# Two transformer blocks: windowed attention, convolution, routed experts, and spatial gating

A Trainium2 kernel in Tile, and a series of changes to it. Each change is traced through the code, then its result is given.

The kernel runs two transformer blocks over 512 tokens of width 1024, issuing its instructions in code order under `tc.manual_schedule()`. Most float32 products are split into high and low `F32R` parts, and `mm3` adds three matmuls for such a product. In the attention phase a loop over 16 `Block` objects computes scores, softmax, transposes and value products, while `Filler` feeds the matmuls of the query projection and of the projections around the convolution between them. Later phases run the routed experts, a 31-tap convolution fed through the `BG` list beside projection matmuls, and a final gated normalisation that stores the output. Pools with fixed slot counts hold the SBUF and PSUM tiles, and tracked accesses to each tile order the engines and the DMA queues.

## The inputs

The reference program's inputs, by name, type and shape:

~~~text
x: float32 [1, 512, 1024]
c: float32 [1, 1024]
ctx: float32 [1, 256, 1024]
c_ctx: float32 [1024]
w_mod: float32 [1, 1024, 6144]
b_mod: float32 [1, 6144]
norm1_g: float32 [1, 1024]
w_in: float32 [1, 1024, 6656]
attn_sink: float32 [1, 4, 4]
conv_w: float32 [1, 3, 1024]
w_proj_attn: float32 [1, 1024, 1024]
w_proj_conv: float32 [1, 1024, 1024]
w_out: float32 [1, 1024, 1024]
norm2_g: float32 [1, 1024]
w_router: float32 [1, 1024, 16]
w_exp_gate: float32 [1, 16, 1024, 1024]
w_exp_up: float32 [1, 16, 1024, 1024]
w_exp_down: float32 [1, 16, 1024, 1024]
final_norm_g: float32 [1024]
p_2: float32 [1, 1, 512, 256]
norm_g_2: float32 [1, 1024]
w_in_2: float32 [1, 1024, 8192]
b_in_2: float32 [1, 8192]
a_ln_g_2: float32 [1, 1024]
a_ln_b_2: float32 [1, 1024]
a_ws_2: float32 [1, 8, 128, 128]
a_bs_2: float32 [1, 8, 128]
b_conv_w_2: float32 [1, 31, 1024]
b_conv_b_2: float32 [1, 1024]
b_gn_g_2: float32 [1, 1024]
b_gn_b_2: float32 [1, 1024]
w_pa_2: float32 [1, 1024, 1024]
w_pb_2: float32 [1, 1024, 1024]
w_out_2: float32 [1, 1024, 1024]
ple_norm_g_2: float32 [1, 1024]
w_ple_gate_2: float32 [1, 1024, 1024]
w_ple_2: float32 [1, 256, 1024]
final_g_2: float32 [1024]
~~~

## The kernel

This version passes the check below. Parts that the changes do not touch are left out, as marked.

~~~python
from contextlib import ExitStack
import numpy as np
import concourse.bass as bass
import concourse.tile as tile
from concourse import mybir
from concourse._compat import with_exitstack
F32 = mybir.dt.float32
F32R = mybir.dt.float32r
BF16 = mybir.dt.bfloat16
AF = mybir.ActivationFunctionType
OP = mybir.AluOpType
PSUM = bass.MemoryType.PSUM
T, D, L, HD, NE, CAP = 512, 1024, 256, 64, 16, 64
KT = D // 128
NT = T // 128
NEG = -1e30
def _layout(*parts):
    out, off = {}, 0
    for name, n in parts:
        out[name] = slice(off, off + n)
        off += n
    out["total"] = off
    return out
CL = _layout(("ident", 128), ("sel", 2), ("tok", NT), ("iota", 64),
             ("cos", NT * HD), ("sin", NT * HD), ("mask", 896), ("cmask", 128))
def _constants():
# ... lines 27 to 44 left out
    z2 = np.zeros((128, 256), np.float32)
    c[:, CL["mask"]] = np.concatenate([z2, prev, z, nxt, z2], 1)
    c[:, CL["cmask"]] = ((q // 64) >= (k // 64))
    c[:, CL["iota"]] = np.arange(1, 65)[None]
    return c
@with_exitstack
def tile_two_blocks(ctx: ExitStack, tc: tile.TileContext, a, out):
    nc = tc.nc
    ACT, DVE, PE, POOL, SP = nc.scalar, nc.vector, nc.tensor, nc.gpsimd, nc.sync
    ctx.enter_context(tc.manual_schedule())
    cp = ctx.enter_context(tc.tile_pool(name="cp", bufs=1))
    bp = ctx.enter_context(tc.tile_pool(name="bp", bufs=11))
    wp = ctx.enter_context(tc.tile_pool(name="wp", bufs=2))
    dp = ctx.enter_context(tc.tile_pool(name="dp", bufs=1, space=bass.MemoryType.DRAM))
    def big(name, shape, dt=F32):
        return bp.tile([128] + shape, dt, name=name, tag="B")
    def flat(name):
        v = a[name]
        if len(v.shape) > 1:
            names = " ".join(f"d{i}" for i in range(len(v.shape)))
            v = v.rearrange(f"{names} -> ({names})")
        return v
    def rows(name):
        v = flat(name)
        return v.rearrange("(r p) -> r p", p=128), v.shape[0] // 128
    def brow(name, off, n):
        return bass.AP(tensor=a[name].tensor, offset=a[name].offset + off, ap=[[0, 128], [1, n]])
    kvp = ExitStack()
    pe_ = ExitStack()
    ep = pe_.enter_context(tc.tile_pool(name="ep", bufs=6))
    pa = ExitStack()
    pz = ExitStack()
    cur = {"ps": pz.enter_context(tc.tile_pool(name="psA", bufs=6, space=PSUM, reuse_waits="tile"))}
    def bank(name="pb", shape=(512,), dt=F32):
        return cur["ps"].tile([128] + list(shape), dt, name=name, tag="b")
    def bank2(name="s2"):
        return cur["ps"].tile([128, 1024], F32, name=name, tag="s2", bufs=1)
    nc0 = CL["cos"].start
    cst = cp.tile([128, nc0], F32, name="cst")
    ACT.dma_start(out=cst, in_=a["consts"][:, 0:nc0])
    def C(name):
        s = CL[name]
        return cst[:, s] if s.stop <= nc0 else cst2[:, s.start - nc0:s.stop - nc0]
    ident = C("ident")
    vc = ep.tile([16, 128], F32, name="vc", tag="vc", bufs=1)
    x_d = a["x"][0].rearrange("(t p) d -> p t d", p=128)
    xb = [big(f"x{i}", [2, D]) for i in range(2)]
    cb = big("ctx", [2, D])
    SP.dma_start(out=xb[0], in_=x_d[:, 0:2])
    for i, n in enumerate(("c", "c_ctx")):
        SP.dma_start(out=vc[8 * i:8 * i + 8], in_=rows(n)[0])
    SP.dma_start(out=xb[1], in_=x_d[:, 2:4])
    groups = [["norm1_g", "b_mod", "conv_w", "norm2_g", "b_conv_b_2", "b_gn_g_2", "b_gn_b_2",
               "final_norm_g", "norm_g_2"],
# ... lines 99 to 118 left out
    def mod_load(n):
        w = ep.tile([128, KT, 256], F32, name="wm", tag="wm")
        SP.dma_start(out=w, in_=w_mod[:, n * 256:n * 256 + 256].rearrange("(k p) n -> p k n", p=128))
        return w
    mws = {n: mod_load(n) for n in (0, 4)}
    DVE.memset(vt[3], 0.0)
    cols = [cp.tile([128, 128], F32, name=f"cols{gi}") for gi in range(4)]
    def column(name, i, n=1):
        gi, r = col[name]
        return cols[gi][:, r + i:r + i + n]
    def ctap(tap, ct):
        r = tap * 8 + ct
        gi, r = (1, used[1] + r) if r < c1 else ((2, r - c1) if r < c1 + 128 else (3, r - c1 - 128))
        return cols[gi][:, r:r + 1]
    def brows(tag, name, off=0, n=D, q=None):
        t_ = gp.tile([128, n], F32, name=tag + name, tag=tag)
        (q or POOL).dma_start(out=t_, in_=brow(name, off, n))
        return t_
    cp.tile([128, 24], F32, name="pad")
    mhalf = cp.tile([128, 1], F32, name="mhalf")
    DVE.memset(mhalf, -0.5)
    onec = cp.tile([128, 1], F32, name="onec")
    DVE.memset(onec, 1.0)
    def power(dst):
        POOL.tensor_tensor(dst, dst, mhalf.to_broadcast(list(dst.shape)), op=OP.pow)
    def rstd(dst, src, n, eps):
        DVE.tensor_scalar(dst, src, 1.0 / n, eps, op0=OP.mult, op1=OP.add)
        power(dst)
    zer = ep.tile([1, 512], BF16, name="zer", tag="zer", bufs=1)
    DVE.memset(zer, 0.0)
    def warm(n):
        p_ = bank()
        for i in range(n):
            PE.matmul(p_, zer[:, 0:128], zer, start=(i == 0), stop=(i == n - 1))
    def halves(w, *kind):
        return [(w[512 * h:512 * h + 512], 512 * n) + (kind if n and h else ()) for n in range(2) for h in range(2)]
    class Weights:
        def __init__(self, specs, allocs=None):
            self.allocs = {} if allocs is None else allocs
            self.specs, self.raw, self.parts = specs, {}, {}
            self.nd = self.ns = 0
        def load(self, upto):
            while self.nd <= min(upto, len(self.specs) - 1):
# ... lines 162 to 164 left out
                raw = wp.tile([128, k, n], F32, name="wr", tag="wr")
# ... lines 166 to 168 left out
        def begin(self):
# ... lines 170 to 181 left out
            else:
                hi = wp.tile([128] + sh, F32R, name="wh", tag="wh")
                lo = wp.tile([128] + sh, F32R, name="wl", tag="wl")
            self.parts[i] = (hi, lo)
            self.load(i + 2)
            return raw, hi, lo
        def steps(self, i, n=4, lo_engine=None):
            if i < self.ns or i >= len(self.specs):
                return []
# ... lines 191 to 202 left out
        def split(self, upto):
            while self.ns <= min(upto, len(self.specs) - 1):
                for f in self.steps(self.ns):
                    f()
        def get(self, i):
            if i not in self.parts and self.specs[i][2:] == ("raw",):
                assert self.ns == i
                self.load(i)
                self.ns += 1
                return self.raw.pop(i)
            self.split(i)
            return self.parts.pop(i)
    class Split:
        def __init__(self, name, n, alloc=None, k=KT):
# ... lines 217 to 220 left out
            self.l = [alloc(f"{name}l{i}", [self.per, n], F32R) for i in range(nb)]
        def hi(self, k, s=slice(None)):
            return self.h[k // self.per][:, k % self.per, s]
        def lo(self, k, s=slice(None)):
            return self.l[k // self.per][:, k % self.per, s]
        def put(self, k, src, s=slice(None)):
            ACT.activation(self.hi(k, s), src, AF.Copy)
            DVE.tensor_sub(self.lo(k, s), src, self.hi(k, s).bitcast(F32))
    def mm3(ps, ah, al, bh, bl, first, last):
        PE.matmul(ps, ah, bh, start=first, stop=False)
        PE.matmul(ps, ah, bl, start=False, stop=False)
        PE.matmul(ps, al, bh, start=False, stop=last)
    def gemm_ct(ps, w, m, xs, nk=KT):
        wh, wl = w
        ms = slice(m * 128, m * 128 + 128)
        for k in range(nk):
            mm3(ps, wh[:, k, ms], wl[:, k, ms], xs.hi(k), xs.lo(k), k == 0, k == nk - 1)
            yield
    def gemm_tc(ps, w, t, xs, nk=KT):
        wh, wl = w
        ts = slice(t * 128, t * 128 + 128)
# ... lines 242 to 245 left out
    def run(gen):
        for _ in gen:
            pass
    class Filler:
        def __init__(self):
            self.q, self.late, self.acc, self.steps = [], [], 0.0, 0
        def add(self, gen):
            self.q.append(gen)
        def defer(self, steps, fn):
            self.late.append([steps, fn])
        def tick(self):
# ... lines 257 to 262 left out
        def fill(self, n):
            while n > 0 and self.q:
                try:
                    next(self.q[0])
                    n -= 1
                    self.steps -= 1
                    self.tick()
                except StopIteration:
                    self.q.pop(0)
        def share(self):
            self.acc += self.steps / self.shares if self.steps > 0 else 0
            self.shares -= 1
            n = int(self.acc + 1e-6)
            self.acc -= n
            self.fill(n)
        def flush(self):
            while self.late:
                self.late.pop(0)[1]()
        def drain(self):
            self.fill(1e9)
        def run(self, gen):
            for _ in gen:
                self.tick()
    F = Filler()
    p_ = bank()
    PE.transpose(p_[:, :16], vc, ident[:16, :16])
    sT = cp.tile([128, KT, 32], F32, name="sT", tag="sT")
    DVE.memset(sT, 0.0)
    ACT.activation(sT[:, :, 0:2], p_[:, :16].rearrange("p (i k) -> p k i", i=2), AF.Silu)
    modc = cp.tile([128, 16, 2], F32, name="modc")
    modd = cp.tile([128, 16], F32, name="modd")
    def put_cols(gi, n=128):
        p_ = bank()
        PE.transpose(p_[:, :n], vt[gi][:n], ident[:n, :n])
        ACT.activation(cols[gi][:, :n], p_[:, :n], AF.Copy)
    def mod_rows(w, pool, bufs=2):
# ... lines 299 to 303 left out
        mr = pool.tile([128, 256], F32, name="mr", tag="mr", bufs=bufs)
# ... lines 305 to 313 left out
    ss = cp.tile([128, 6], F32, name="ss")
    rs = cp.tile([128, 6], F32, name="rs")
    xt = [big(f"xt{i}", [4, 512]) for i in range(2)]
    ct_ = ep.tile([128, 8, 256], F32, name="ctxT", tag="ctxT", bufs=1)
    def src6(t):
        return xb[t // 2][:, t % 2] if t < 4 else cb[:, t - 4]
# ... lines 320 to 346 left out
    W = Weights(specs)
    ci = [0]
    def nextw():
        i = ci[0]
        ci[0] += 1
        return i, W.get(i)
# ... lines 353 to 359 left out
    identr = cp.tile([128, 128], F32R, name="identr")
# ... lines 361 to 376 left out
    ga1 = cp.tile([128, 8, 2], F32, name="ga1")
    hc = Split("hc", 256)
    hx = Split("hx", 512)
    def gain1(k0):
        ks = slice(k0, k0 + 2)
        DVE.tensor_scalar(ga1[:, ks], modc[:, 8 + k0:10 + k0, :], 1.0, None, op0=OP.add)
        DVE.tensor_mul(ga1[:, ks], ga1[:, ks], column("norm1_g", k0, 2)[:, :, None].to_broadcast([128, 2, 2]))
    full = ep.tile([128, 2, 512], F32, name="full", tag="full", bufs=1)
# ... lines 385 to 393 left out
    def open_sums(banks):
        for p_ in banks:
            PE.matmul(p_, zer[:, 0:128], zer, start=True, stop=False)
        return banks
# ... lines 398 to 405 left out
    def hxs(i):
        for k in (2 * i, 2 * i + 1):
            modulated(hx, xt[k // 4][:, k % 4], k, 0)
    def hcs(i):
        for k in (2 * i, 2 * i + 1):
            modulated(hc, ct_[:, k], k, 1)
    def kvs(acc, w, i, parts):
        for k in (2 * i, 2 * i + 1):
            kv_mm(acc, w, k, parts)
# ... lines 415 to 428 left out
    cst2 = cp.tile([128, CL["cmask"].start - nc0], F32, name="cst2", tag="cst2")
    SP.dma_start(out=cst2, in_=a["consts"][:, nc0:CL["cmask"].start])
    sink = cp.tile([128, 16], F32, name="sink")
    SP.dma_start(out=sink, in_=brow("attn_sink", 0, 16))
    wr_ = cp.tile([128, KT, 16], F32, name="wr_")
# ... lines 434 to 489 left out
    kv = kvp.enter_context(tc.tile_pool(name="kv", bufs=1, reuse_waits="tile"))
    sp = pa.enter_context(tc.tile_pool(name="spA", bufs=2, reuse_waits="tile"))
    def rope(ps, t0):
        r = sp.tile([128, 2, 4, 64], F32, name="rope", tag="rope", bufs=1)
        s = sp.tile([128, 2, 4, 64], F32, name="ropes", tag="ropes", bufs=1)
        pv = ps.rearrange("p t (h d) -> p t h d", d=64)
        cs = C("cos").rearrange("p (t d) -> p t d", d=64)[:, t0:t0 + 2, None, :].to_broadcast([128, 2, 4, 64])
        DVE.tensor_mul(r, pv, cs)
        sn = C("sin").rearrange("p (t h z f) -> p t h z f", h=2, z=2, f=16)
        p5 = ps.rearrange("p t (q h z f) -> p t q h z f", h=2, z=2, f=16)
        s5 = s.rearrange("p t q (h z f) -> p t q h z f", h=2, z=2, f=16)
        for j in range(2):
            for h in range(2):
                DVE.tensor_mul(s5[:, j, :, h], p5[:, j, :, h, ::-1, :],
                               sn[:, t0 + j, None, h].to_broadcast([128, 4, 2, 16]))
        DVE.tensor_add(r, r, s)
        return r
    kT = [kv.tile([128, 2, 768], F32R, name=f"kT{g}", tag=f"kT{g}") for g in range(4)]
    V = kv.tile([128, 6, 256], F32, name="V", tag="V")
# ... lines 509 to 517 left out
    def k_T(part, kst):
        for g in range(4):
            p_ = bank("pT", (2, 2, 128), F32R)
            for j in range(2):
                for z in range(2):
                    PE.transpose(p_[:, z, j, :], kst[:, j, g, z].rearrange("p a d -> p (a d)"), identr)
            dst = kT[g][:, :, part * 256:part * 256 + 256].rearrange("p z (j q) -> p z j q", j=2)
            ACT.activation(dst, p_.bitcast(F32), AF.Copy)
# ... lines 526 to 538 left out
    sink8 = cp.tile([128, 16], F32, name="sink8")
    DVE.tensor_scalar(sink8, sink, 8.0, None, op0=OP.mult)
    oT = [big(f"oT{i}", [4, 512]) for i in range(2)]
    yT = [big(f"yT{i}", [4, 512]) for i in range(2)]
    qTs = {}
    qdone = [-1]
    lead = [5]
    def ahead(nxt, step):
        if nxt and step >= lead[0]:
            nxt.pop(0)()
    def q_group(g):
        i, w = nextw()
        nxt = W.steps(i + 1)
        qT = big("qT", [4, 512], F32R)
        qTs[g] = qT
        def q_T(tp, qst):
            for hp in range(2):
                p_ = bank("pT", (2, 2, 128), F32R)
                for hh in range(2):
                    for j in range(2):
                        PE.transpose(p_[:, hh, j, :], qst[:, j, 2 * hp + hh].rearrange("p a d -> p (a d)"), identr)
                dst = qT[:, 2 * hp:2 * hp + 2, tp * 256:tp * 256 + 256].rearrange("p i (j q) -> p i j q", j=2)
                ACT.activation(dst, p_.bitcast(F32), AF.Copy)
            if tp:
                qdone[0] = g
        for tp in range(2):
            pq = bank("pq", (2, 256))
            for j in range(2):
                for s, _ in enumerate(gemm_tc(pq[:, j], w, 2 * tp + j, hx)):
                    ahead(nxt, 8 * tp + 4 * j + s)
                    yield
            qr = rope(pq, 2 * tp)
            qst = sp.tile([128, 2, 4, 2, 64], F32R, name="qst", tag="qst", bufs=1)
            q4 = qst.rearrange("p j (u i) a d -> p (j u) (i a) d", i=2)
            q2 = qr.rearrange("p j (u i) d -> p (j u) i d", i=2)
            ACT.activation(q4[:, :, 0::3], q2, AF.Copy)
            F.defer(2, lambda q4=q4, q2=q2: DVE.tensor_sub(q4[:, :, 1:3], q2, q4[:, :, 0::3].bitcast(F32)))
            F.defer(9, lambda tp=tp, qst=qst: q_T(tp, qst))
    def ct_chunk(xs, post, hooks=None):
        i, w = nextw()
        nxt = W.steps(i + 1)
        hooks = hooks or {}
        for m in range(2):
            p_ = bank()
            for s, _ in enumerate(gemm_ct(p_, w, m, xs)):
                ahead(nxt, 8 * m + s)
                for h in hooks.get(8 * m + s, ()):
                    h()
                yield
            post(m, p_)
    WIDE = [(t, h) for h in range(2) for t in range(NT)]
    DEEP = [(0, 0), (1, 0), (0, 1), (1, 1), (2, 0), (2, 1), (3, 0), (3, 1)]
    def tc512(xs, post, order, hooks=None, cut=False, split=True):
        ws, ps = {}, {}
        hooks = hooks or {}
        nxt = []
        for u, (t, h) in enumerate(order):
            if h not in ws:
                i, ws[h] = nextw()
                assert not nxt
                nxt = W.steps(i + 1) if split or not h else []
            pieces = 2 if cut and t == NT - 1 else 1
            if t not in ps:
                ps[t] = [bank() for c in range(pieces)]
            ts = slice(t * 128, t * 128 + 128)
            for c in range(pieces):
                cs = slice(c * 256, c * 256 + 256) if pieces > 1 else slice(0, 512)
                p_ = ps[t][c][:, 0:cs.stop - cs.start]
                for kk in range(4):
                    k = 4 * h + kk
                    mm3(p_, xs.hi(k, ts), xs.lo(k, ts), ws[h][0][:, kk, cs], ws[h][1][:, kk, cs], k == 0,
                        k == KT - 1)
                    if not c:
                        if nxt and (order is WIDE or u > 0 or kk):
                            r = 2 if order is DEEP and 1 not in ws else 1
                            for f in nxt[:r]:
                                f()
                            nxt = nxt[r:]
                        for f in hooks.get(4 * u + kk, ()):
                            f()
                if h:
                    post(t, cs, p_)
    def mod_hooks(h, dst, add, after):
        w = []
        def step(k):
# ... lines 624 to 634 left out
    bmp = cp.tile([128, 32], F32, name="bmp")
# ... lines 636 to 638 left out
    def mod_columns(c, acc_):
        p_ = bank("pb", (4,))
        for j in range(4):
            cs = slice(256 * (j // 2) + j % 2, 256 * (j // 2) + 256, 2)
            PE.matmul(p_[:, j:j + 1], acc_[:, cs], onec, start=True, stop=True)
        DVE.tensor_add(modd[:, c - 24:c - 20], p_, bmp[:, c - 24:c - 20])
    def conv_posts(j):
        zt = []
        def post_u(m, p_):
            if not m:
                zt.append(sp.tile([128, 2, 514], F32, name="zs", tag="zs", bufs=1))
# ... lines 650 to 653 left out
        def post_c(m, p_):
# ... lines 655 to 659 left out
            for tap in (1, 2):
                DVE.scalar_tensor_tensor(y, zs[:, m, tap:tap + 512], column("conv_w", 8 * tap + ct), y,
                                         op0=OP.mult, op1=OP.add)
        def post_b(m, p_):
            y = yT[(2 * j + m) // 4][:, (2 * j + m) % 4]
            DVE.tensor_mul(y, p_, y)
        return post_u, post_c, post_b
    class Block:
        def __init__(self, g, b):
            self.g, self.b = g, b
            self.kb = kb = [t for t in (b - 1, b, b + 1) if 0 <= t < NT]
            self.nl = nl = len(kb) * 128
            self.n = n = nl + 256
            self.full = len(kb) == 3
            if self.full:
                self.cols = [(128, 512, 128, 256), (1024, 768, 768, 0)]
            elif not b:
                self.cols = [(0, 256, 0, 384), (1024, 1280, 1024, 384)]
            else:
                self.cols = [(256, 0, 0, 0), (1280, 1024, 1024, 0)]
            self.keys = [4, 5] + kb if b == NT - 1 else kb + [4, 5]
            self.P, self.pt, self.nk = [], {}, n // 128
        def scores(self, u):
            g, kb, nl, n = self.g, self.kb, self.nl, self.n
            if not u:
                self.m4 = sp.tile([128, 4], F32, name="m4", tag="m4")
                self.sm = sp.tile([128, 4], F32, name="sm", tag="sm")
            m4, sm = self.m4, self.sm
            s3 = cur["ps"].tile([128, 1536], F32, name="s3", tag="s3", bufs=1)
            ks = (slice(kb[0] * 128, kb[0] * 128 + nl), slice(512, 768))
            def product(i, c, z):
                q = qTs[g][:, 2 * u + i, self.b * 128:self.b * 128 + 128]
                c0, k_ = self.cols[i][c], ks[c]
                d_ = s3[:, c0:c0 + k_.stop - k_.start]
                if z and tiled:
                    r = slice(64 * i, 64 * i + 64)
                    PE.matmul(d_, q[r], kT[g][r, 1, k_], start=False, stop=True, tile_position=(64 * i, 0))
                else:
                    PE.matmul(d_, q, kT[g][:, z, k_], start=(z == 0), stop=(z == 1))
            for c in range(2):
                tiled = not c or not self.full
                for i, z in ((0, 0), (1, 0), (0, 1), (1, 1)) if tiled else ((0, 0), (0, 1), (1, 0), (1, 1)):
                    product(i, c, z)
            for i in range(2):
                h = 2 * u + i
                s0, m0 = self.cols[i][2:]
                p_ = sp.tile([128, 640], F32, name="P", tag="P", bufs=8)
                self.P.append(p_)
                DVE.tensor_tensor_reduce(p_[:, :n], s3[:, s0:s0 + n], C("mask")[:, m0:m0 + n], 1.0,
                                         sink8[:, 4 * g + h:4 * g + h + 1], op0=OP.add, op1=OP.max,
                                         accum_out=m4[:, h:h + 1])
                DVE.tensor_scalar(m4[:, h:h + 1], m4[:, h:h + 1], -0.125, None, op0=OP.mult)
                ACT.activation(p_[:, :n], p_[:, :n], AF.Exp, bias=m4[:, h:h + 1], scale=0.125,
                               accum_out=sm[:, h:h + 1])
        def normalize(self):
            g, sm = self.g, self.sm
            e4 = sp.tile([128, 4], F32, name="e4", tag="e4")
            DVE.tensor_add(e4, sink[:, 4 * g:4 * g + 4], self.m4)
            ACT.activation(e4, e4, AF.Exp)
            DVE.tensor_add(sm, sm, e4)
            DVE.reciprocal(sm, sm)
            for i in range(4):
                DVE.tensor_scalar(self.P[i][:, :self.n], self.P[i][:, :self.n], sm[:, i:i + 1], None, op0=OP.mult)
        def turn(self, kk):
            p_ = bank("pT", (4, 128))
            for i in range(4):
                c = (kk + 2) % 5 if self.full and i % 2 else kk
                PE.transpose(p_[:, i, :], self.P[i][:, c * 128:c * 128 + 128], ident)
            self.pt[kk] = sp.tile([128, 2, 2, 128], F32, name="PT", tag="PT", bufs=4)
            ACT.activation(self.pt[kk], p_.rearrange("p (i h) q -> p i h q", h=2), AF.Copy)
        def value(self, kk):
            if not kk:
                self.po = bank("po", (2, 128))
            g, vi = self.g, self.keys[kk]
            for h in range(2):
                PE.matmul(self.po[64 * h:64 * h + 64], V[:, vi, g * 64:g * 64 + 64], self.pt[kk][:, :, h, :],
                          start=(kk == 0), stop=(kk == self.nk - 1), tile_position=(0, 64 * h))
            if kk == self.nk - 1:
                ACT.activation(oT[g // 2][:, 2 * (g % 2):2 * (g % 2) + 2, self.b * 128:self.b * 128 + 128], self.po,
                               AF.Copy)
        def values(self, c):
            if c % 2:
                return
            for kk in (c - 2, c - 1):
                if kk >= 0:
                    self.value(kk)
            for kk in (c, c + 1):
                if kk < self.nk:
                    self.turn(kk)
        def late(self):
            if self.nk == 5:
                self.value(4)
    def order():
        n = 0
        for g in range(4):
            if g < 3:
                yield q_group(g + 1)
            for post in conv_posts(g):
                hooks = {}
                if n < 8:
                    if n % 2 == 0:
                        macc = sp.tile([128, 512], F32, name="macc", tag="macc", bufs=1)
                    hooks = mod_hooks(n % 2, macc, False, lambda c=24 + 2 * (n - 1), m=macc: mod_columns(c, m))
                yield ct_chunk(hx, post, hooks)
                n += 1
    todo = list(order())
    pz.close()
    cur["ps"] = pa.enter_context(tc.tile_pool(name="psQ", bufs=5, space=PSUM, reuse_waits="tile"))
    F.defer(6, lambda: k_T(0, kst[0]))
    F.defer(13, lambda: k_T(1, kst[1]))
    F.defer(20, lambda: k_T(2, kst[2]))
    F.run(q_group(0))
    for it in todo:
        F.add(it)
    blocks = [Block(g, b) for g in range(4) for b in range(4)] + [None]
    older = old = None
    F.steps, F.shares = 16 * len(todo), 10 * len(blocks)
    for n, new in enumerate(blocks):
        if new:
            while qdone[0] < new.g:
                F.fill(1)
        for i in range(5):
            if new and i in (0, 2):
                new.scores(i // 2)
            F.share()
            if new and i == 3:
                new.normalize()
            if not i and older:
                older.late()
            if old:
                old.values(i)
            F.share()
        older, old = old, new
    if older:
        older.late()
    F.drain()
    F.flush()
    pa.close()
    kvp.close()
    gp = ctx.enter_context(tc.tile_pool(name="gp", bufs=1, reuse_waits="tile"))
    pq2 = ExitStack()
    bp2 = pq2.enter_context(tc.tile_pool(name="bp2", bufs=7, reuse_waits="tile"))
    tp = pq2.enter_context(tc.tile_pool(name="tp", bufs=4, reuse_waits="tile"))
    pb = ExitStack()
    cur["ps"] = pb.enter_context(tc.tile_pool(name="psB", bufs=8, space=PSUM, reuse_waits="tile"))
    def big2(name, shape, dt=F32):
        return bp2.tile([128] + shape, dt, name=name, tag="B2")
    def tmp(name="t", shape=(512,), dt=F32):
        return tp.tile([128] + list(shape), dt, name=name, tag="t")
    one = gp.tile([128, 128], F32, name="one")
    DVE.memset(one, 1.0)
    def gate_start(tag, off):
        g_ = gp.tile([128, D], F32, name=tag, tag=tag)
# ... lines 813 to 816 left out
    def gate_row(dst):
        p_ = bank()
        PE.matmul(p_, one, dst, start=True, stop=True)
        ACT.activation(dst, p_, AF.Copy)
# ... lines 821 to 823 left out
    def bigm(name, shape, dt):
        mg_.append(0)
        return (big2 if len(mg_) in (1, 3) else big)(name, shape, dt)
# ... lines 827 to 837 left out
    def eload(tags):
        for tag in tags.split():
            i = len(etiles)
            if i < len(elist) and not (tag == "wr" and i >= len(elist) - 14):
                w, k, nc_ = elist[i]
                if tag == "X":
                    t_ = [gp.tile([128, D], F32, name="ewa", tag="g1b"),
                          cp.tile([128, CL["cmask"].start - nc0], F32, name="ewb", tag="cst2")[:, 0:D]]
# ... lines 846 to 849 left out
                t_ = epools[tag].tile([128, 2048], F32, name="ew", tag=tag)
# ... lines 851 to 857 left out
        def gate(m, p_):
            sg[m] = tmp("sg")
            ACT.activation(sg[m], p_, AF.Sigmoid)
        def proj_a(m, p_):
            DVE.tensor_mul(sg[m], p_, sg[m])
            sg[m + 2] = sg[m]
        def proj_c(m, p_):
            DVE.tensor_mul(sg[m], p_, sg[m])
            DVE.tensor_add(sg[m], sg[m], sg[m + 2])
            mg.put(2 * j + m, sg[m])
# ... lines 868 to 881 left out
    for i in range(2):
        SP.dma_start(out=xr[i], in_=x_d[:, 2 * i:2 * i + 2])
    def xrow(t, s=slice(None)):
        return xr[t // 2][:, t % 2, s]
    def half(n):
        return slice(n * 512, n * 512 + 512)
    def dcol(k):
        return slice(256 * (k // 2) + k % 2, 256 * (k // 2) + 256, 2)
    ga2 = cp.tile([128, 8], F32, name="ga2")
# ... lines 891 to 893 left out
    rb = cp.tile([128, 16], F32, name="rb")
# ... lines 895 to 900 left out
    aff = gp.tile([128, NT, 32], F32, name="aff")
    DVE.memset(aff, 0.0)
    DVE.tensor_copy(aff[:, :, 16], C("tok"))
    x1_d = dp.tile([T, D], F32, name="x1_d")
    def s1(t):
        return aff[:, t, 17:18]
    sq1 = cp.tile([128, NT, 2], F32, name="sq1")
    lg = gp.tile([128, NT, 16], F32, name="lg")
    affT = tp.tile([128, 512], F32, name="affT", tag="t")
    tops = tp.tile([128, 512], F32, name="tops", tag="t")
    pp = tops[:, 128:256].rearrange("p (t c) -> p t c", t=NT)
    DVE.memset(affT, 3.0)
    tri_ = cp.tile([128, 512], BF16, name="tri_", tag="sT")
# ... lines 914 to 917 left out
    def small(name, n):
        return cp.tile([128, n], F32, name=name, tag=name, bufs=2)
    def post_x1(t, s_, pv):
        DVE.tensor_mul(pv, pv, g1b[:, s_])
        DVE.tensor_add(xrow(t, s_), pv, xrow(t, s_))
# ... lines 923 to 939 left out
    def x1_put(t):
        ACT.dma_start(out=x1_d[t * 128:t * 128 + 128], in_=xrow(t))
# ... lines 942 to 955 left out
    def soft(t):
        sm = mxs[t][:, 1:2]
        DVE.reciprocal(sm, sm)
        DVE.tensor_scalar(aff[:, t, :16], lg[:, t], sm, None, op0=OP.mult)
    pw_d = dp.tile([128, NT, D], F32, name="pw_d")
# ... lines 961 to 1040 left out
    psC = pc.enter_context(tc.tile_pool(name="psC", bufs=2, space=PSUM, reuse_waits="tile"))
    cur["ps"] = psC
    def bank3(name):
        return psC.tile([128, 2, 512], F32, name=name, tag="s2", bufs=3)
# ... lines 1045 to 1065 left out
    thr = cp.tile([16, 1], F32, name="thr")
# ... lines 1067 to 1082 left out
    post = gp.tile([128, NT, 32], F32, name="post", tag="post")
# ... lines 1084 to 1096 left out
    onehot(1)
    def gather(*ks):
        for k in ks:
            p_ = bank("pg", (128,))
# ... lines 1101 to 1103 left out
    gt_ = cp.tile([128, 8], F32, name="gt_")
    sl = cp.tile([128, 8], F32, name="sl")
    ix = cp.tile([128, 8], mybir.dt.uint32, name="ix")
# ... lines 1107 to 1129 left out
    GT = []
    def slots_T(p):
# ... lines 1132 to 1136 left out
        ACT.activation(GT[0][:, p % 4], p_, AF.Copy)
    def pair_gemm(ps, i0, lhs, side=()):
        for q in range(4):
            for f in side[q:q + 1]:
# ... lines 1141 to 1161 left out
    def combine(p, ts):
        for t in ts:
            for n in range(2):
                combine_half(p, t, n)
# ... lines 1166 to 1173 left out
    ae = cp.tile([128, NT, 2], F32, name="ae")
    sq4 = cp.tile([128, NT, 2, 2], F32, name="sq4")
    xf = []
    def xrow2(t, s=slice(None)):
        return xf[t // 2][:, t % 2, s]
    def x2_half(t, n, tile_):
# ... lines 1180 to 1198 left out
    W = Weights(specs, {"mx": lambda sh: (big3("wxh", sh, F32R), big("wxl", sh, F32R))})
# ... lines 1200 to 1203 left out
    for p in range(8):
        i0 = 24 * p
        def xlhs(k, e):
            return xe[:, p % 2, k, 64 * e:64 * e + 64]
# ... lines 1208 to 1238 left out
        if p == 5:
            fng = gp.tile([128, D], F32, name="fng", tag="g1b")
            cst3 = cp.tile([128, CL["cmask"].start - nc0], F32, name="cst3", tag="cst2")
            ACT.dma_start(out=fng, in_=brow("final_norm_g", 0, D))
        py = bank3("py")
        def hlhs(k, e):
            return hb[:, 1, k * 128 + 64 * e:k * 128 + 64 * e + 64]
# ... lines 1246 to 1254 left out
        strip = gp.tile([128, 128], F32R, name="strip", tag="post")
# ... lines 1256 to 1283 left out
    cv = ctx.enter_context(tc.tile_pool(name="cv", bufs=9, reuse_waits="tile"))
    bp3 = ctx.enter_context(tc.tile_pool(name="bp3", bufs=4, reuse_waits="tile"))
    tq = ctx.enter_context(tc.tile_pool(name="tq", bufs=3, reuse_waits="tile"))
    cur["ps"] = ctx.enter_context(tc.tile_pool(name="psD", bufs=8, space=PSUM, reuse_waits="tile"))
    def big3(name, shape, dt=F32):
        return bp3.tile([128] + shape, dt, name=name, tag="B3")
    def tm(name="t", shape=(512,)):
        return tq.tile([128] + list(shape), F32, name=name, tag="t")
    bvb = cst3[:, 0:D]
    st = gp.tile([128, NT, 4, 6], F32, name="st")
    mv = cp.tile([128, NT, 2], F32, name="mv")
# ... lines 1295 to 1309 left out
    dg = cv.tile([128, NT, 128], F32, name="dg", tag="cv")
    jk = cv.tile([128, 512], F32, name="jk", tag="cv")
# ... lines 1312 to 1316 left out
    def x2_diag(t):
        DVE.tensor_scalar(dg[:, t], ident, ae[:, t, 1:2], None, op0=OP.mult)
    def xf_row(t):
        ACT.activation(xrow2(t), xrow2(t), AF.Copy, scale=ae[:, t, 0:1])
    w0 = W.steps(0)
    def w0_do(n):
        for _ in range(n):
            w0.pop(0)()
    hT = {}
    def h2_T(t, k):
        if not t:
            hT[k] = bank("hT", (NT, 128))
        PE.matmul(hT[k][:, t], xrow2(t, slice(k * 128, k * 128 + 128)), dg[:, t], start=True, stop=True)
# ... lines 1330 to 1388 left out
    def spatial_mask():
        DVE.tensor_mul(wsb[:, 0], wsb[:, 0], cmk[:, None, :].to_broadcast([128, 8, 128]))
    def spatial_T(n):
        p_ = bank("pT", (4, 128))
        for g in range(4):
            PE.transpose(p_[:, g], wsb[:, 0, 4 * n + g], ident)
        ACT.activation(wsT[:, 0, 4 * n:4 * n + 4], p_, AF.Copy)
    def spatial_bias(n):
        p2 = bank("pT", (4, 128))
        PE.matmul(p2, one, wsT[:, 0, 4 * n:4 * n + 4], start=True, stop=True)
        for g in range(4):
            DVE.scalar_tensor_tensor(wsT[:, 1, 4 * n + g], p2[:, g], column("a_ln_b_2", 4 * n + g),
                                     wsb[:, 1, 4 * n + g], op0=OP.mult, op1=OP.add)
    bhooks = {0: ({}, {}), 1: ({}, {1: [spatial_mask], 6: [lambda: spatial_T(0)], 9: [lambda: spatial_T(1)],
                                    11: [lambda: spatial_bias(0)], 14: [lambda: spatial_bias(1)]}),
              2: ({}, {4 * t: [lambda t=t: xf_row(t)] for t in range(NT)}), 3: ({}, {})}
    BG = []
    def bg(n):
        while n > 0 and BG:
            for f in BG.pop(0):
                if f:
                    f()
            n -= 1
    bgf = [0.0]
    def run_bg(gen, rate):
        for _ in gen:
            bgf[0] += rate
            k = int(bgf[0])
            bgf[0] -= k
            bg(k)
    cin, co = {}, {}
    gsp = gp.tile([128, 2, 512], F32R, name="gsp", tag="g2b")
    def gn_split(src):
        ACT.activation(gsp[:, 0], src, AF.Copy)
        POOL.tensor_tensor(gsp[:, 1], src, gsp[:, 0].bitcast(F32), op=OP.subtract)
    def conv_tap(ct, k):
        def f():
            if k == 0:
                co[ct] = cv.tile([128, 512], F32, name="co", tag="cv")
                DVE.tensor_scalar(co[ct], cin[ct][:, 0:512], ctap(0, ct), column("b_conv_b_2", ct), op0=OP.mult,
                                  op1=OP.add)
            else:
                DVE.scalar_tensor_tensor(co[ct], cin[ct][:, k:k + 512], ctap(k, ct), co[ct], op0=OP.mult, op1=OP.add)
        return f
    def gn_center(ct):
        p_ = bank()
        for z in range(2):
            PE.matmul(p_, cmat, gsp[:, z], start=(z == 0), stop=(z == 1))
        sq = tm("sq")
        ACT.activation(sq, p_, AF.Square)
        ACT.activation(co[ct], p_, AF.Copy)
        sqs[ct] = sq
    sqs = {}
    def gn_var(ct):
        for z in range(2):
            PE.matmul(pvar[:64], strip[:, 31 - ct:95 - ct], gsp[:, z], start=(ct == 0 and z == 0),
                      stop=(ct == 7 and z == 1))
    def gn_steps(ct):
        return [lambda: gn_split(co[ct]), lambda: gn_center(ct), lambda: gn_split(sqs.pop(ct)), lambda: gn_var(ct)]
    def conv_bg(ct):
        gn = dict(zip((2, 7, 11, 16), gn_steps(ct - 1))) if ct else {}
        for k in range(31):
            BG.append([conv_tap(ct, k), gn.get(k)])
    for j in range(4):
        sg = {}
        def post_g(m, p_):
            sg[m] = tm("sg")
            ACT.activation(sg[m], p_, AF.Sigmoid, bias=column("b_in_2", (AG0 // 128) + 2 * j + m))
        def post_ab(m, p_):
            ct = 2 * j + m
            cin[ct] = cv.tile([128, 542], F32, name="cin", tag="cv")
            DVE.memset(cin[ct][:, 0:30], 0.0)
            DVE.scalar_tensor_tensor(cin[ct][:, 30:542], p_, column("b_in_2", (AB0 // 128) + ct), sg[m], op0=OP.add,
                                     op1=OP.mult)
            conv_bg(ct)
# ... lines 1464 to 1472 left out
    vr = cp.tile([128, 2, NT], F32, name="vr")
    def v_stats():
        for t in range(NT):
            DVE.bn_aggr(mv[:, t], st[:, t].rearrange("p a b -> p (a b)"))
        rstd(vr[:, 0], mv[:, :, 1], 1, 1e-5)
    def v_shift():
        DVE.scalar_tensor_tensor(vr[:, 1], mv[:, :, 0], -1.0, vr[:, 0], op0=OP.mult, op1=OP.mult)
    def v_norm(t):
        r = v[t // 2][:, t % 2]
        ACT.activation(r, r, AF.Identity, bias=vr[:, 1, t:t + 1], scale=vr[:, 0, t:t + 1])
# ... lines 1483 to 1487 left out
        def f(name, shape, dt=F32):
            n[0] += 1
            return (big3 if names[n[0] - 1] else big)(name, shape, dt)
# ... lines 1491 to 1494 left out
        def post_u(m, p_):
            ct = 2 * j + m
            ACT.activation(ug[:, ct % 4], p_, AF.Gelu_apprx_tanh, bias=column("b_in_2", ct))
# ... lines 1498 to 1518 left out
        def post_ga(m, p_):
            ct = 2 * j + m
            ACT.activation(ma[ct // 4][:, ct % 4], p_, AF.Sigmoid, bias=column("b_in_2", (GA0 // 128) + ct))
        def post_pa(m, p_):
            ct = 2 * j + m
            DVE.tensor_mul(ma[ct // 4][:, ct % 4], p_, ma[ct // 4][:, ct % 4])
# ... lines 1525 to 1528 left out
        def post_gb(m, p_):
            ct = 2 * j + m
            ACT.activation(gb[ct // 4][:, ct % 4], p_, AF.Sigmoid, bias=column("b_in_2", (GB0 // 128) + ct))
# ... lines 1532 to 1541 left out
    rvs = cv.tile([64, 512], F32R, name="rvs", tag="cv")
# ... lines 1543 to 1572 left out
    sq2 = cp.tile([128, NT, 2], F32, name="sq2", tag="sq2")
    sq3 = cp.tile([128, NT, 3], F32, name="sq3", tag="sq3")
# ... lines 1575 to 1577 left out
    def norm3(t):
# ... lines 1579 to 1581 left out
        x3r[t] = [cv.tile([128, 512], F32, name="x3r", tag="cv") for _ in range(2)]
        for n in range(2):
            DVE.scalar_tensor_tensor(x3r[t][n], xrow2(t, half(n)), r, plg[:, half(n)], op0=OP.mult, op1=OP.mult)
    def put_x3(t):
        ts = slice(t * 128, t * 128 + 128)
        for n in range(2):
            p_ = bank("pT", (4, 128))
            for i in range(4):
                PE.transpose(p_[:, i], x3r[t][n][:, i * 128:i * 128 + 128], ident)
            ACT.activation(x4.h[n][:, :, ts], p_, AF.Copy)
            DVE.tensor_sub(x4.l[n][:, :, ts], p_, x4.h[n][:, :, ts].bitcast(F32))
    def post_x3(n, t, cs, p_):
        DVE.tensor_add(xrow2(t, half(n)), p_, xrow2(t, half(n)))
        ACT.activation(tm("jk"), xrow2(t, half(n)), AF.Square, scale=D ** -0.5, accum_out=sq2[:, t, n:n + 1])
    tc512(m2, lambda *x: post_x3(0, *x), WIDE)
    x4 = Split("x4", 512, mix((1, 1, 0, 0)))
    tc512(m2, lambda *x: post_x3(1, *x), DEEP,
          {14: [lambda: norm3(0)], 18: [lambda: norm3(1)], 20: [lambda: put_x3(0)], 26: [lambda: norm3(2)],
           28: [lambda: put_x3(1)]})
    pwt = [big(f"pw{i}", [2, D]) for i in range(2)]
    for i in range(2):
        SP.dma_start(out=pwt[i], in_=pw_d[:, 2 * i:2 * i + 2])
    norm3(3)
    def gate_x4(cs, p_):
        t_ = tm()[:, 0:cs.stop - cs.start]
        ACT.activation(t_, p_, AF.Sigmoid)
        return t_
    def add_x4(t, cs, t_):
        DVE.tensor_mul(t_, pwt[t // 2][:, t % 2, cs], t_)
        DVE.tensor_add(xrow2(t, cs), t_, xrow2(t, cs))
    def square_x4(t, cs, i):
        ACT.activation(tm("jk")[:, 0:cs.stop - cs.start], xrow2(t, cs), AF.Square, scale=D ** -0.5,
                       accum_out=sq3[:, t, i:i + 1])
    def finish(t):
        r = rr[:, t:t + 1]
        DVE.scalar_tensor_tensor(r, sq3[:, t, 0:1], 1e-6, sq3[:, t, 1:2], op0=OP.add, op1=OP.add)
        if t == NT - 1:
            DVE.tensor_add(r, r, sq3[:, t, 2:3])
        power(r)
        DVE.scalar_tensor_tensor(xrow2(t, half(1)), xrow2(t, half(1)), r, fgb[:, half(1)], op0=OP.mult, op1=OP.mult)
        SP.dma_start(out=out_d[:, t, half(1)], in_=xrow2(t, half(1)))
        ACT.activation(xrow2(t, half(0)), xrow2(t, half(0)), AF.Copy, scale=r)
        SP.dma_start(out=out_d[:, t, half(0)], in_=xrow2(t, half(0)))
    def post_x4a(t, cs, p_):
        t_ = gate_x4(cs, p_)
        add_x4(t, cs, t_)
        square_x4(t, cs, 0)
        DVE.tensor_mul(xrow2(t, cs), xrow2(t, cs), fgb[:, cs])
    def post_x4b(t, cs, p_):
        cs = slice(512 + cs.start, 512 + cs.stop)
        t_ = gate_x4(cs, p_)
        if t < NT - 1:
            add_x4(t, cs, t_)
            square_x4(t, cs, 1)
            if t < NT - 2:
                finish(t)
        elif cs.stop < D:
            finish(t - 1)
            add_x4(t, cs, t_)
        else:
            square_x4(t, slice(512, 768), 1)
            add_x4(t, cs, t_)
            square_x4(t, cs, 2)
            finish(t)
    tc512(x4, post_x4a, WIDE, {3: [lambda: put_x3(2)], 7: [lambda: put_x3(3)]})
    tc512(x4, post_x4b, DEEP, None, True, False)
_INS = ['x', 'c', 'ctx', 'c_ctx', 'w_mod', 'b_mod', 'norm1_g', 'w_in', 'attn_sink', 'conv_w', 'w_proj_attn',
        'w_proj_conv', 'w_out', 'norm2_g', 'w_router', 'w_exp_gate', 'w_exp_up', 'w_exp_down', 'final_norm_g',
        'p_2', 'norm_g_2', 'w_in_2', 'b_in_2', 'a_ln_g_2', 'a_ln_b_2', 'a_ws_2', 'a_bs_2', 'b_conv_w_2',
        'b_conv_b_2', 'b_gn_g_2', 'b_gn_b_2', 'w_pa_2', 'w_pb_2', 'w_out_2', 'ple_norm_g_2', 'w_ple_gate_2',
        'w_ple_2', 'final_g_2']
def kernel(**inputs):
    import concourse.bacc as _bacc
    from concourse.bass_utils import run_bass_kernel_spmd as _run
    nc = _bacc.Bacc("TRN2", target_bir_lowering=False, num_devices=1, dynamic_dma_scratch_size=2048)
    arrays = {n: np.ascontiguousarray(inputs[n]) for n in _INS}
    arrays["consts"] = _constants()
    aps = {n: nc.dram_tensor(n, v.shape, mybir.dt.from_np(v.dtype), kind="ExternalInput").ap()
           for n, v in arrays.items()}
    out = nc.dram_tensor("out", (1, T, D), F32, kind="ExternalOutput").ap()
# ... lines 1662 to 1666 left out
~~~

## The check

Each version is built for the chip and then run in the instruction-level simulator with its race detector on. The run must end, and the outputs must be finite and agree with the reference within bounds. A version can fail by a data race (a PSUM bank conflict among them), a semaphore race, a deadlock, NaN or inf, wrong values, a read of memory that it has not written, or a refusal by the build. The simulator fills memory that was never written with NaN and refuses most reads of bytes that still belong to an earlier tile. Tile gives a tile its slot at its first write; tiles of one tag take their slots in the order in which the code first writes them, while other ready work may be reordered; a deadlock over slots is found when the kernel is built.

## Change 1, to the kernel above

~~~diff
--- before.py
+++ after.py
@@ -1410,12 +1410,14 @@
                     f()
             n -= 1
     bgf = [0.0]
+    def some_bg(rate):
+        bgf[0] += rate
+        k = int(bgf[0])
+        bgf[0] -= k
+        bg(k)
     def run_bg(gen, rate):
         for _ in gen:
-            bgf[0] += rate
-            k = int(bgf[0])
-            bgf[0] -= k
-            bg(k)
+            some_bg(rate)
     cin, co = {}, {}
     gsp = gp.tile([128, 2, 512], F32R, name="gsp", tag="g2b")
     def gn_split(src):
@@ -1446,7 +1448,7 @@
     def gn_steps(ct):
         return [lambda: gn_split(co[ct]), lambda: gn_center(ct), lambda: gn_split(sqs.pop(ct)), lambda: gn_var(ct)]
     def conv_bg(ct):
-        gn = dict(zip((2, 7, 11, 16), gn_steps(ct - 1))) if ct else {}
+        gn = dict(zip((2, 10, 14, 21), gn_steps(ct - 1))) if ct else {}
         for k in range(31):
             BG.append([conv_tap(ct, k), gn.get(k)])
     for j in range(4):
~~~

The bookkeeping of `run_bg` moves into a helper `some_bg`, and in `conv_bg` the last three group-norm steps move to later taps, from 7, 11, 16 to 10, 14, 21. Two things are to be checked: whether each `tq` tile written between `gn_center` and the second `gn_split` finds a slot without waiting on `sq`, and whether `gsp` is fully read before each `gn_split` overwrites it.

`tq` has `bufs=3` under one tag. Its printed writers while `BG` entries run are `post_g`, with `sg[0]` and `sg[1]`, and `gn_center`, with `sq`. `post_ab` makes the last read of each `sg[m]`. `conv_bg` puts `gn_center` at entry 10 and the second `gn_split`, which pops `sq`, at entry 14. The same step of the next channel lies 31 entries further, so one `sq` is alive at a time. Two `sg` tiles and one `sq` make three, which is the slot count, so none of them waits for `sq` to be released.

`gsp` is written at entry 2 and read by the two `cmat` matmuls at entry 10. It is rewritten at 14, read by the two `pvar` matmuls at 21, and next written at 31 + 2 = 33. Each pair of reads is issued before the following write, and `gsp` is one tracked tile, so the ACT and POOL writes wait for PE. Entry 2 also follows all 31 taps of the channel it splits. `some_bg` holds the same four lines of bookkeeping, so the rate is unchanged.

Verdict: it passes the check.

Result: the version passed the check.

## Change 2, to the kernel above

~~~diff
--- before.py
+++ after.py
@@ -1616,17 +1616,19 @@
         r = rr[:, t:t + 1]
         DVE.scalar_tensor_tensor(r, sq3[:, t, 0:1], 1e-6, sq3[:, t, 1:2], op0=OP.add, op1=OP.add)
         if t == NT - 1:
-            DVE.tensor_add(r, r, sq3[:, t, 2:3])
+            DVE.scalar_tensor_tensor(r, sq3[:, t, 2:3], 1.0 / D, r, op0=OP.mult, op1=OP.add)
         power(r)
         DVE.scalar_tensor_tensor(xrow2(t, half(1)), xrow2(t, half(1)), r, fgb[:, half(1)], op0=OP.mult, op1=OP.mult)
         SP.dma_start(out=out_d[:, t, half(1)], in_=xrow2(t, half(1)))
         ACT.activation(xrow2(t, half(0)), xrow2(t, half(0)), AF.Copy, scale=r)
-        SP.dma_start(out=out_d[:, t, half(0)], in_=xrow2(t, half(0)))
+        (ACT if t == NT - 1 else SP).dma_start(out=out_d[:, t, half(0)], in_=xrow2(t, half(0)))
+    def gain_x4(t):
+        square_x4(t, half(0), 0)
+        DVE.tensor_mul(xrow2(t, half(0)), xrow2(t, half(0)), fgb[:, half(0)])
     def post_x4a(t, cs, p_):
-        t_ = gate_x4(cs, p_)
-        add_x4(t, cs, t_)
-        square_x4(t, cs, 0)
-        DVE.tensor_mul(xrow2(t, cs), xrow2(t, cs), fgb[:, cs])
+        add_x4(t, cs, gate_x4(cs, p_))
+        if t:
+            gain_x4(t - 1)
     def post_x4b(t, cs, p_):
         cs = slice(512 + cs.start, 512 + cs.stop)
         t_ = gate_x4(cs, p_)
@@ -1641,10 +1643,11 @@
         else:
             square_x4(t, slice(512, 768), 1)
             add_x4(t, cs, t_)
-            square_x4(t, cs, 2)
+            DVE.tensor_tensor_reduce(tm("jk")[:, 0:256], xrow2(t, cs), xrow2(t, cs), 1.0, 0.0, op0=OP.mult, op1=OP.add,
+                                     accum_out=sq3[:, t, 2:3])
             finish(t)
     tc512(x4, post_x4a, WIDE, {3: [lambda: put_x3(2)], 7: [lambda: put_x3(3)]})
-    tc512(x4, post_x4b, DEEP, None, True, False)
+    tc512(x4, post_x4b, DEEP, {4: [lambda: gain_x4(NT - 1)]}, True, False)
 _INS = ['x', 'c', 'ctx', 'c_ctx', 'w_mod', 'b_mod', 'norm1_g', 'w_in', 'attn_sink', 'conv_w', 'w_proj_attn',
         'w_proj_conv', 'w_out', 'norm2_g', 'w_router', 'w_exp_gate', 'w_exp_up', 'w_exp_down', 'final_norm_g',
         'p_2', 'norm_g_2', 'w_in_2', 'b_in_2', 'a_ln_g_2', 'a_ln_b_2', 'a_ws_2', 'a_bs_2', 'b_conv_w_2',
~~~

The first-half squaring and gain move into `gain_x4`, run one tile later; the last piece's square sum moves to DVE, and the last store to the ACT queue. Two things are to be checked: whether all terms that `finish` adds from `sq3` carry the same 1/D scale, and whether `gain_x4(t)` follows both first-half additions and precedes `finish(t)` for every tile.

`square_x4` runs `AF.Square` with `scale=D ** -0.5`, so columns 0 and 1 of `sq3` hold sums of x²/D. For tile 3, column 2 now comes from `DVE.tensor_tensor_reduce` with scale 1.0 and start 0.0, a plain sum over columns 768–1023. `finish` multiplies that column by `1.0 / D` as it adds it, only for `t == NT - 1`. Columns 0–511, 512–767 and 768–1023 are each counted once, all scaled by 1/D.

The first `tc512` uses `WIDE` without `cut`, so `post_x4a` is called once per tile, with columns 0–511. `add_x4` issues its multiply and add there, and the next call runs `gain_x4(t - 1)`, covering tiles 0, 1 and 2. Hook 4 of the second `tc512` falls at u = 1, kk = 0, and runs `gain_x4(NT - 1)`. The first `post_x4b` follows u = 2, so every `finish` is later. Inside `gain_x4` the square precedes the gain, and the tracked read holds DVE back. The ACT-queue store waits in the same way for the copy that writes its source.

Verdict: it passes the check.

Result: the version passed the check.

## Change 3, to the kernel above

~~~diff
--- before.py
+++ after.py
@@ -691,7 +691,7 @@
                 q = qTs[g][:, 2 * u + i, self.b * 128:self.b * 128 + 128]
                 c0, k_ = self.cols[i][c], ks[c]
                 d_ = s3[:, c0:c0 + k_.stop - k_.start]
-                if z and tiled:
+                if z:
                     r = slice(64 * i, 64 * i + 64)
                     PE.matmul(d_, q[r], kT[g][r, 1, k_], start=False, stop=True, tile_position=(64 * i, 0))
                 else:
~~~

In `scores`, every `z=1` product now uses the 64-row tile of its head, including the context products of full blocks. Two things are to be checked: whether matmuls on row tiles 0 and 64 never write the bank of `s3` columns 512–1024 at the same time, and whether each head's half `q[r]` with `kT[g][r, 1]` supplies the whole correction its score needs.

For a full block `self.cols` is `[(128, 512, 128, 256), (1024, 768, 768, 0)]`. At `c = 1` head 0 writes `s3` columns 512–767 and head 1 writes 768–1023. A bank holds 512 fp32 values, so both lie in the middle bank, on all 128 partitions. `tiled` is False there, and the order of (i, z) is (0, 0), (0, 1), (1, 0), (1, 1). Under `if z:` the second runs on rows 0–63 and the fourth on rows 64–127. Between them stands one full-height matmul and no semaphore wait. The Trainium skill's page "PSUM — Partial Sum Buffer" forbids different row tiles to access one bank at the same time and leaves the synchronisation to software. Nothing supplies it.

`q4[:, :, 0::3]` puts the high part in rows 0–63 of head 0 and rows 64–127 of head 1, so `q[r]` is the high half. Its product with `kT[g][r, 1, k_]` is the form that blocks 0 and 3 already use for context keys. The value holds; the two unordered writes to one bank are a data race, first met in `Block(0, 1)`.

Verdict: it fails with a data race.

Result: the version failed with a data race.

~~~text
PsumBankConflict: PSUM bank conflict (core 0): PE WRITE(s3_1304) and the earlier PE WRITE(s3_1304) both use PSUM bank 6, partitions 0-31, and nothing orders them: the earlier instruction is PE instruction #770 and engine PE is only synchronized with PE instructions through #726. PSUM collision: two Tensor Engine matmuls from different row tiles (stationary operands at SBUF partitions 0 and 64, tiling mode 64x128) write the same PSUM bank quadrant (partitions 0-127 and 0-127) without ordering. The PE array runs different row tiles of one tiling mode concurrently; on trn2 this is NRT error 1004 (PSUM_COLLISION) at 4 or more fp32 columns per matmul and silently wrong sums at 1-2 columns. Order the two with a semaphore wait, or put them on different banks. (neuron-cc's scheduler fences such pairs, in a pass concourse does not run; Tile serializes the accesses to each PSUM bank.)
[cut]
~~~

## Change 4, to the kernel above

~~~diff
--- before.py
+++ after.py
@@ -691,15 +691,17 @@
                 q = qTs[g][:, 2 * u + i, self.b * 128:self.b * 128 + 128]
                 c0, k_ = self.cols[i][c], ks[c]
                 d_ = s3[:, c0:c0 + k_.stop - k_.start]
-                if z and tiled:
+                if z:
                     r = slice(64 * i, 64 * i + 64)
                     PE.matmul(d_, q[r], kT[g][r, 1, k_], start=False, stop=True, tile_position=(64 * i, 0))
                 else:
-                    PE.matmul(d_, q, kT[g][:, z, k_], start=(z == 0), stop=(z == 1))
-            for c in range(2):
-                tiled = not c or not self.full
-                for i, z in ((0, 0), (1, 0), (0, 1), (1, 1)) if tiled else ((0, 0), (0, 1), (1, 0), (1, 1)):
-                    product(i, c, z)
+                    PE.matmul(d_, q, kT[g][:, 0, k_], start=True, stop=False)
+            if self.full:
+                steps = ((0, 0, 0), (0, 1, 0), (1, 0, 0), (0, 1, 1), (1, 0, 1), (1, 1, 0), (0, 0, 1), (1, 1, 1))
+            else:
+                steps = [(i, c, z) for c in range(2) for z in range(2) for i in range(2)]
+            for st_ in steps:
+                product(*st_)
             for i in range(2):
                 h = 2 * u + i
                 s0, m0 = self.cols[i][2:]
~~~

Every `z=1` score product now uses its head's 64-row tile, and full blocks issue their eight products in a new interleaved order. Two things are to be checked: whether products on different row tiles that can overlap always write different banks of `s3`, and whether head 0's context sum in columns 512–768 is complete before head 1's `start=True` clears that bank's written bits.

In a full block `self.cols` puts head 0 in `s3` columns 128–511 and 512–767, and head 1 in 1024–1407 and 768–1023. With 512 fp32 values to a bank, both context ranges share the middle bank. In `steps`, the fourth product (0, 1, 1) runs on rows 0–63 and writes 512–767; the eighth, (1, 1, 1), runs on rows 64–127 and writes 768–1023. The neighbours do differ in bank: the fourth and fifth write the middle and third, the seventh and eighth the first and middle. The fourth and eighth do not. Three matmuls stand between them, but no semaphore wait. The Trainium skill's page "PSUM — Partial Sum Buffer" makes software responsible for keeping row tiles apart in a bank, and issue order alone is no such wait.

Head 0's context sum starts at the second product and ends at the fourth; head 1's `start=True` in that bank is the sixth. Writes of PE land in issue order, so the sum is complete when the bits are cleared, and its data stays. The bank shared by two row tiles makes the first full block, `Block(0, 1)`, a data race.

Verdict: it fails with a data race.

Result: the version failed with a data race.

~~~text
PsumBankConflict: PSUM bank conflict (core 0): PE WRITE(s3_1304) and the earlier PE WRITE(s3_1304) both use PSUM bank 6, partitions 0-31, and nothing orders them: the earlier instruction is PE instruction #768 and engine PE is only synchronized with PE instructions through #726. PSUM collision: two Tensor Engine matmuls from different row tiles (stationary operands at SBUF partitions 0 and 64, tiling mode 64x128) write the same PSUM bank quadrant (partitions 0-127 and 0-127) without ordering. The PE array runs different row tiles of one tiling mode concurrently; on trn2 this is NRT error 1004 (PSUM_COLLISION) at 4 or more fp32 columns per matmul and silently wrong sums at 1-2 columns. Order the two with a semaphore wait, or put them on different banks. (neuron-cc's scheduler fences such pairs, in a pass concourse does not run; Tile serializes the accesses to each PSUM bank.)
[cut]
~~~
